# A change to a kernel

A Trainium2 kernel in Tile. Each change is traced through the code before it is run; then its result is given, and at the end why.

## The inputs

From the reference program:

~~~python
D_MODEL = 1024
BATCH = 1
SEQ = 1024
DEPTH = 2
HEAD_DIM = 64
SB_HEADS = 4
MLA_HEADS = 6
MLA_Q_RANK = 256
MLA_KV_RANK = 128
MLA_NOPE = 64
MLA_ROPE = 32
MLA_V = 64
MLA_QK = MLA_NOPE + MLA_ROPE
ROPE_THETA = 10000.0
SW_HEADS = 6
SW_KV_HEADS = 2
WINDOW = 128
REL_BUCKETS = 32
REL_MAX_DIST = 128
BLOCK = 128
D_FF = 2816
CONV_W = 3
EPS = 1e-6
NEG = -1e30
D_MIX = SB_HEADS * HEAD_DIM + MLA_HEADS * MLA_V + SW_HEADS * HEAD_DIM
IN_SPLITS = (SB_HEADS * HEAD_DIM, SB_HEADS * HEAD_DIM, SB_HEADS * HEAD_DIM,
             MLA_Q_RANK, MLA_KV_RANK, MLA_ROPE,
             SW_HEADS * HEAD_DIM, SW_KV_HEADS * HEAD_DIM, SW_KV_HEADS * HEAD_DIM)
D_IN = 3 * SB_HEADS * HEAD_DIM + MLA_Q_RANK + MLA_KV_RANK + MLA_ROPE + (SW_HEADS + 2 * SW_KV_HEADS) * HEAD_DIM
kernel_name = 'hybrid_sb_mla_swa_convffn_block'
~~~

The reference program's inputs, by name, type and shape:

~~~text
x: float32 [1, 1024, 1024]
c: float32 [1, 1024]
positions: int32 [1, 1024]
rel_table: float32 [32, 6]
norm1_g: float32 [2, 1024]
norm2_g: float32 [2, 1024]
w_ada: float32 [2, 1024, 6144]
b_ada: float32 [2, 6144]
w_in: float32 [2, 1024, 1824]
mla_cq_g: float32 [2, 256]
w_uq: float32 [2, 256, 576]
mla_ckv_g: float32 [2, 128]
w_ukv: float32 [2, 128, 768]
mla_qn_g: float32 [2, 96]
mla_kn_g: float32 [2, 96]
sw_qn_g: float32 [2, 64]
sw_kn_g: float32 [2, 64]
sw_sinks: float32 [2, 6]
w_out: float32 [2, 1024, 1024]
w_up: float32 [2, 1024, 5632]
conv_w: float32 [2, 3, 5632]
conv_b: float32 [2, 5632]
w_down: float32 [2, 2816, 1024]
~~~

## The kernel

This version passes the check below. Parts that the changes do not touch are left out, as marked.

~~~python
import math
from contextlib import ExitStack
import numpy as np
import concourse.bass as bass
import concourse.tile as tile
from concourse import bass_utils, mybir
from concourse.masks import make_identity
from concourse._compat import with_exitstack
F32 = mybir.dt.float32
F32R = mybir.dt.float32r
BF16 = mybir.dt.bfloat16
I32 = mybir.dt.int32
# ... lines 13 to 17 left out
P = 128
S = 1024
D = 1024
NB = S // P
KB = D // P
DEPTH = 2
NF = 22
# ... lines 25 to 27 left out
G2 = 11
W5 = 4
WHL = 8
WRAW = 3
HP = 60
LA_M = 3
LA_SB = 1
LA_SW = 2
KA = 4
KN = 1
C_N1, C_N2, C_BADA, C_CW, C_CB = 0, 8, 16, 64, 196
C_CQG, C_CKVG, C_QN, C_KN, C_SQ, C_SK = 240, 242, 243, 244, 245, 246
# ... lines 40 to 43 left out
def hybrid_trunk(ctx, tc, x, cT, pos, rel, w_ada, w_sbqk, w_g3, w_g1, w_g2, w_uq, w_ukv,
# ... lines 45 to 47 left out
    const = ctx.enter_context(tc.tile_pool(name="const", bufs=1))
    sml = ctx.enter_context(tc.tile_pool(name="sml", bufs=2))
    big = ctx.enter_context(tc.tile_pool(name="big", bufs=G4))
    wp = ctx.enter_context(tc.tile_pool(name="wp", bufs=WHL))
# ... lines 52 to 54 left out
    def g4(shape, dt=F32, name="g"):
        return big.tile(shape, dt, tag="g4", name=name)
    def g2(shape, dt=F32, name="h"):
        return big.tile(shape, dt, tag="g2", bufs=G2, name=name)
    def w5(shape, dt=F32, name="w"):
        return big.tile(shape, dt, tag="w5", bufs=W5, name=name)
    def psA(name="pa"):
        return ps.tile([P, S], F32, tag="A", bufs=1, name=name)
    def psB(name="pb"):
        return ps.tile([P, 512], F32, tag="B", bufs=3, name=name)
    def psD(name="pd"):
        return ps.tile([P, 512], F32, tag="D", bufs=3, name=name)
    def mm(o, lh, rh, start, stop):
        pe.matmul(o, lh, rh, start=start, stop=stop)
    def mm3(o, lh, rh, first, last):
        mm(o, lh[0], rh[0], first, False)
        mm(o, lh[0], rh[1], False, False)
        mm(o, lh[1], rh[0], False, last)
    def f(ap):
        return ap.bitcast(F32)
    ident = const.tile([P, P], F32, name="ident")
# ... lines 76 to 84 left out
    for n, (step, base, cm) in enumerate(((-1, -1, 1), (-1, 0, 1), (1, 0, -1))):
# ... lines 86 to 108 left out
    for b in range(NB):
        t = g4([P, D], name=f"xin{b}")
        nc.sync.dma_start(t[:], x[b * P:(b + 1) * P, :])
        xin.append(t)
# ... lines 113 to 116 left out
    ang = g2([P, NB, 16], name="ang")
    kk = g2([P, NB, 16], name="kk")
# ... lines 119 to 125 left out
    for dst, shift in ((sinT, 0.0), (cosT, 0.25)):
# ... lines 127 to 135 left out
        last_silu.append(act.activation(dst[:], dst[:], AF.Sin))
# ... lines 137 to 139 left out
    x0 = dtile([KB, P, S], F32, "x0")
    x1 = [dtile([KB, P, 512], F32, f"x1_{X}") for X in range(2)]
    LX = [(l, X) for l in range(DEPTH) for X in range(2)]
# ... lines 143 to 149 left out
    d_mix = {(l, X, fb): dtile([P, 2, 512], F32R, f"dmix{l}{X}{fb}") for l, X in LX for fb in range(KB)}
    def dma(o, i):
        o, i = (t.bitcast(F32) if t.dtype == F32R else t for t in (o, i))
        nc.sync.dma_start(o, i)
# ... lines 154 to 161 left out
    def after(ins, prev):
        for p in prev:
            tc.add_manual_dep(ins.ins, p.ins.name, mybir.DependencyInfo(
                mybir.DependencyClass.NoSync, mybir.DependencyReason.DATA), reason="act table order")
    def split_raw(raw, shape, name, lo_eng=None, new=None, prev=()):
        new = new or (lambda n: wp.tile(shape, F32R, tag="whl", name=n))
        hi, lo = new(f"{name}_h"), new(f"{name}_l")
        after(act.copy(hi[:], raw[:]), prev)
        (lo_eng or pool).tensor_tensor(lo[:], raw[:], f(hi[:]), op=ALU.subtract)
        return hi, lo
    def split_w(dram_ap, shape, name, lo_eng=None, new=None):
        raw = wp.tile(shape, F32, tag="wraw", bufs=WRAW, name=f"{name}_r")
        dma(raw[:], dram_ap)
        return split_raw(raw, shape, name, lo_eng, new)
    def junk():
        return sml.tile([P, 256], BF16, tag="junk", bufs=1, name="junk")
    def step(cost, fn, *args):
        return (cost, lambda: fn(*args))
    def run(steps):
        for _, fn in steps:
            fn()
    def merge(main, fill):
        tm, tf = sum(c for c, _ in main), sum(c for c, _ in fill)
        out, i, am, af = [], 0, 0.0, 0.0
        for s in main:
            out.append(s)
            am += s[0]
            while i < len(fill) and af * tm <= tf * am:
                af += fill[i][0]
# ... lines 191 to 215 stand in the diff
            dve.scalar_tensor_tensor(acc[:], raw[:], sil[:, k:k + 1], acc[:],
                                     op0=ALU.mult, op1=ALU.add)
        if k == KB - 1:
            for hf in range(2):
                q = psB(f"adat{l}_{g}_{hf}")
                for j in range(4):
                    jj = hf * 4 + j
                    pe.transpose(q[:, j * P:(j + 1) * P], acc[:, jj * P:(jj + 1) * P], ident[:])
                c0 = g * 8 + hf * 4
                m = mods[l][:, c0:c0 + 4]
                dve.tensor_reduce(m, q[:].rearrange("p (a b) -> p a b", b=P), axis=AX.X, op=ALU.add)
                dve.tensor_tensor(m, m, colt[l][:, C_BADA + c0:C_BADA + c0 + 4], op=ALU.add)
                if g in (1, 4):
                    o = (0 if g == 1 else 8) + hf * 4
                    gcol = (C_N1 if g == 1 else C_N2) + hf * 4
                    dve.scalar_tensor_tensor(amod[l][:, o:o + 4], m, 1.0, colt[l][:, gcol:gcol + 4],
                                             op0=ALU.add, op1=ALU.mult)
    def ada_steps(l, gs):
        return [(0.1, lambda g=g, k=k: ada_step(l, g, k)) for g in gs for k in range(KB)]
# ... lines 235 to 237 left out
    def norm_steps(l, which, X):
        st = {}
        def sums():
            acc = g2([P, 512], name=f"nacc{l}{which}{X}")
            act.activation(acc[:], xsl(X, 0), AF.Square)
            for k in range(1, KB):
                sq = g2([P, 512], name=f"nsq{k}")
                act.activation(sq[:], xsl(X, k), AF.Square)
                dve.tensor_tensor(acc[:], acc[:], sq[:], op=ALU.add)
            q = psB(f"nms{l}{which}{X}")
            for b in range(4):
                mm(q[:, b:b + 1], acc[:, b * P:(b + 1) * P], ones[:, 0:1], True, True)
            v = sml.tile([P, 4], F32, tag="nv", name="nv")
            dve.tensor_scalar(v[:], q[:, 0:4], 1.0 / D, EPS, op0=ALU.mult, op1=ALU.add)
            rsqrt(v[:], 4)
            t = g2([P, 4, P], name="nt")
            dve.tensor_tensor(t[:], ident[:].unsqueeze(1).to_broadcast([P, 4, P]),
                              v[:].unsqueeze(2).to_broadcast([P, 4, P]), op=ALU.mult)
            r = st["r"] = psB(f"nr{l}{which}{X}")
            mm(r[:], ones[:], t[:].rearrange("p a b -> p (a b)"), True, True)
            hs[l, which, X] = ([], [])
        def pair(kp):
            hi = g4([P, 2, 512], F32R, name=f"hh{X}_{kp}")
            lo = g4([P, 2, 512], F32R, name=f"hl{X}_{kp}")
            for j in range(2):
                k = kp * 2 + j
                o = (0 if which == 1 else 8) + k
                a = amod[l][:, o:o + 1]
                o = (0 if which == 1 else 24) + k
                b = mods[l][:, o:o + 1]
                xr = g2([P, 512], name="nxr")
                dve.tensor_tensor(xr[:], xsl(X, k), st["r"][:], op=ALU.mult)
                act.activation(hi[:, j, :], xr[:], AF.Identity, scale=a, bias=b)
                if j:
                    act.activation(xr[:], xr[:], AF.Identity, scale=a, bias=b)
                else:
                    dve.tensor_scalar(xr[:], xr[:], a, b, op0=ALU.mult, op1=ALU.add)
                (dve if j else pool).tensor_tensor(lo[:, j, :], xr[:], f(hi[:, j, :]), op=ALU.subtract)
            hs[l, which, X][0].append(hi)
            hs[l, which, X][1].append(lo)
        return [(1.0, sums)] + [step(0.0, pair, kp) for kp in range(4)]
    def hslice(h, k, c0=0, n=512):
        return (h[0][k // 2][:, k % 2, c0:c0 + n], h[1][k // 2][:, k % 2, c0:c0 + n])
    def combine(o, n, targets, name):
# ... lines 282 to 284 left out
        act.copy(tmp[row0:row0 + 64, :n], o[oth:oth + 64, :n])
        for (_, ap, c, cn) in targets:
            dve.tensor_tensor(ap, o[row0:row0 + 64, c:c + cn], tmp[row0:row0 + 64, c:c + cn], op=ALU.add)
    def mix_out(l, X, fb, src):
        t = g4([P, 2, 512], F32R, name=f"mixo{fb}")
        act.copy(t[:, 0, :], src)
        pool.tensor_tensor(t[:, 1, :], src, f(t[:, 0, :]), op=ALU.subtract)
        dma(d_mix[l, X, fb][:], t[:])
    ropet = {}
    def proj(l, X):
        col, row = colt[l], rowt[l]
        st = {}
# ... lines 297 to 332 left out
        def sb_block(m):
            wh, wl = split_w(w_sbqk[l, m], [P, KB, P], f"wsb{m}", lo_eng=dve if m % 2 else pool)
# ... lines 335 to 421 left out
        def lat_w(g):
# ... lines 423 to 429 left out
        def up_proj(g, b):
            if b == 0:
                st["ssm", g] = sml.tile([P, 4, 6], F32, tag="ssm", name="ssm")
                st["q", g] = w5([P, 4, 3, 96], name=f"q{g}")
                st["k", g] = w5([P, 4, 3, 98], name=f"k{g}")
                pool.memset(st["k", g][:, :, :, 96:98], 1.0)
            if b % 2 == 0:
                st["v", g] = g4([P, 2, 3, P], F32R, name=f"v{g}_{b}")
            ssm = st["ssm", g]
            bs = slice(b * P, (b + 1) * P)
            la = [st["lat", fb] for fb in range(3)]
            q = psB(f"mq{b}_{g}")
            for k in range(2):
                mm3(q[:, :288], (la[k][:, 0, bs], la[k][:, 1, bs]), st["wq", g][k], k == 0, k == 1)
            q3 = q[:, :288].rearrange("p (h d) -> p h d", d=96)
            qd = st["q", g][:, b]
            act.copy(qd, q3)
# ... lines 447 to 449 left out
            kv = psB(f"mkv{b}_{g}")
            mm3(kv[:, :384], (la[2][:, 0, bs], la[2][:, 1, bs]), st["wkv", g], True, True)
            kv3 = kv[:, :384].rearrange("p (h d) -> p h d", d=P)
            kd = st["k", g][:, b, :, 0:64]
            act.copy(kd, kv3[:, :, 0:64])
# ... lines 455 to 458 left out
            act.copy(vd[:, :, 0:64], kv3[:, :, 64:128])
            dve.tensor_tensor(vd[:, :, 64:128], kv3[:, :, 64:128], f(vd[:, :, 0:64]), op=ALU.subtract)
            if b % 2:
                dma(d_mv[l, X, g][:, b - 1:b + 1], st["v", g][:])
        def qk_apply(g):
# ... lines 464 to 469 left out
            ts = slice(X * 4, X * 4 + 4)
# ... lines 471 to 485 left out
        def ml_operand(hd, qk):
            g, r = hd // 3, hd % 3
            src, gcol, nr, dst = ((st["q", g], C_QN, 96, d_mq), (st["k", g], C_KN, 97, d_mk))[qk]
            t = g4([97, 2, 512], F32R, name=f"mop{hd}")
            q = psB(f"mt{hd}_{qk}")
            for b in range(4):
                pe.transpose(q[0:nr, b * P:(b + 1) * P], src[:, b, r, 0:nr], ident[:])
            act.activation(t[0:nr, 0, :], q[0:nr, :], AF.Copy, scale=col[0:nr, gcol:gcol + 1])
            dve.scalar_tensor_tensor(t[0:96, 1, :], q[0:96, :], col[0:96, gcol:gcol + 1], f(t[0:96, 0, :]),
                                     op0=ALU.mult, op1=ALU.subtract)
            d = dst[l, X, hd]
            dma(d[0, 0:nr, :], t[0:nr, 0, :])
            dma(d[1, 0:96, :], t[0:96, 1, :])
        c1, c2, c3, cs = 4.2, 5.1, 3.9, 5.1
        G1 = [step(c1, tm_block, "wg1", w_g1, 416, b, ev1) for b in range(4)]
        G2 = [step(c2, tm_block, "wg2", w_g2, 512, b, ev2) for b in range(4)]
        SB = [step(cs, sb_block, m) for m in range(4)]
        G3 = [step(c3, tm_block, "wg3", w_g3, 384, b, ev3) for b in range(4)]
        lat = [step(0, lat_rstd), step(0, rope_key), step(0, lat_w, 0)]
        lat += [step(0, lat_scale, b) for b in range(4)]
        lat += [step(0.7, lat_transpose, fb) for fb in range(3)]
# ... lines 507 to 513 stand in the diff
        keyt = g4 if X else g2
        mix = {}
        sw = {}
        def sw_load(g):
            q = sw["q", g] = []
            for r in range(3):
                t = g2([P, 512], F32R, name=f"swq{r}{g}")
                dma(t[:], d_sw[l, X, r][g])
                q.append(t)
            k2 = sw["k", g] = g4([P, 640], F32R, name=f"swk{g}")
            kl = sw["kl", g] = g4([64, 640], F32R, name=f"swkl{g}")
            v = sw["v", g] = g4([P, 5, P], F32R, name=f"swv{g}")
            src = [(1, X, slice(P, 640), slice(0, 512))]
            if X:
                src.append((0, 0, slice(0, P), slice(384, 512)))
            for n, Y, ds, ss in src:
                for p in range(2):
                    dma(k2[p * 64:p * 64 + 64, ds], d_sw[l, Y, 3][g, 0:64, ss])
                dma(kl[0:64, ds], d_sw[l, Y, 3][g, 64:128, ss])
                dma(v[:, 1:5] if n else v[:, 0:1], (d_vsw[l, Y][:] if n else d_vsw[l, Y][:, 3:4])[:, :, g, :])
            t = sw["b", g] = g4([P, 3, 256], name=f"bias{g}")
            for r in range(3):
                base = tz[g * 3 + r]
                dma(t[:, r, :], bass.AP(base.tensor, base.offset + 127, [[383, P], [1, 256]]))
            if g == 0:
                for r in range(3):
                    mix[5 + r] = g2([P, 512], name=f"mix{5 + r}")
                ns = sw["ns"] = sml.tile([P, 6], F32, tag="nsink", name="nsink")
                dve.tensor_scalar(ns[:], row[:, R_SINK:R_SINK + 6], -1.0, None, op0=ALU.mult)
        def sw_front(n, g):
            head = X == 0 and n == 0
            k0 = P if head else n * P
            W, bo = (P, P) if head else (256, 0)
            st = psA(f"sw{n}_{g}")
            s = sw["s", n, g] = g4([P, 3, 256], name=f"sws{n}_{g}")
            s3 = st[:, :768].rearrange("p (r k) -> p r k", k=256)
            ks = slice(k0, k0 + 256)
            for r in range(3):
                q_ = sw["q", g][r][:, n * P:(n + 1) * P]
                mm(s3[:, r, :], q_, sw["k", g][:, ks], r != 1, False)
                mm(s3[:, r, :], q_[0:64], sw["kl", g][0:64, ks], False, r != 0)
# ... lines 555 to 558 left out
            with tc.high_priority(HP):
                dve.tensor_tensor(s[:, :, :W], s3[:, :, :W], sw["b", g][:, :, bo:bo + W], op=ALU.add)
                dve.tensor_reduce(m[:], s[:, :, :W], axis=AX.X, op=ALU.max, negate=True)
                dve.tensor_tensor(m[:], m[:], sw["ns"][:, 3 * g:3 * g + 3], op=ALU.min)
                for r in range(3):
                    act.activation(s[:, r, :W], s[:, r, :W], AF.Exp, bias=m[:, r:r + 1],
                                   accum_out=sm[:, r:r + 1])
            dve.tensor_tensor(e[:], sk, m[:], op=ALU.add)
            act.activation(e[:], e[:], AF.Exp)
# ... lines 568 to 596 stand in the diff
            q2 = g2([P, 512], F32R, name=f"sbq{hd}")
            k2 = keyt([P, LK], F32R, name=f"sbk{hd}")
            kl = keyt([64, LK], F32R, name=f"sbkl{hd}")
            v = keyt([P, 4 * (X + 1), P], F32R, name=f"sbv{hd}")
            dma(q2[:], d_sb[l, X, m][r])
            for Y in range(X + 1):
                ys = slice(Y * 512, Y * 512 + 512)
                src = d_sb[l, Y, 2 + m]
                for p in range(2):
                    dma(k2[p * 64:p * 64 + 64, ys], src[r, 0:64])
                dma(kl[:, ys], src[r, 64:128])
                dma(v[:, Y * 4:Y * 4 + 4], d_vsb[l, Y][:, :, hd, :])
            sbo[hd] = (q2, k2, kl, v)
        def sb_front(hd, u):
            q2, k2, kl, _ = sbo[hd]
            pr = []
            for i in (2 * u, 2 * u + 1):
                L = (i + 1) * P
                qs = slice((i - 4 * X) * P, (i - 4 * X) * P + P)
                st = psA(f"sb{hd}_{i}")
                for c in range(0, L, 512):
# ... lines 618 to 620 left out
                    mm(st[:, c:c + nn], q2[:, qs], k2[:, c:c + nn], True, False)
                    mm(st[:, c:c + nn], q2[0:64, qs], kl[:, c:c + nn], False, not diag)
                    if diag:
                        mm(st[:, L - P:L], identb[:], mask_strict[:], False, True)
                w = keyt([P, LK], name=f"sbw{hd}_{i}")
                a = keyt([P, LK], name=f"sba{hd}_{i}")
                with tc.high_priority(HP):
                    act.activation(a[:, :L], st[:, :L], AF.Sigmoid, scale=-1.0)
                    act.activation(w[:, :L], st[:, :L], AF.Sigmoid)
                dve.tensor_tensor_scan(a[:, 0:L][:, ::-1], a[:, 0:L][:, ::-1],
                                       one1[:].to_broadcast([P, L]), 1.0, op0=ALU.mult, op1=ALU.mult)
# ... lines 632 to 668 stand in the diff
            c = (u - 2 * X) * 256
            combine(o, 256, [(r0, mix[fb][r0:r0 + 64, c:c + 256], 0, 256)], name)
# ... lines 671 to 685 stand in the diff
            q = g4([97, 2, 512], F32R, name=f"mlq{hd}")
            kh = keyt([97, LK], F32R, name=f"mlkh{hd}")
            kl = keyt([96, LK], F32R, name=f"mlkl{hd}")
            v = w5([P, 9, P], F32R, name=f"mlv{hd}")
            pool.memset(f(v[:, 8, :]), 1.0)
            dma(q[0:96], d_mq[l, X, hd][:, 0:96, :].rearrange("a p n -> p a n"))
            for Y in range(X + 1):
                ys = slice(Y * 512, Y * 512 + 512)
                dma(kh[:, ys], d_mk[l, Y, hd][0])
                dma(kl[:, ys], d_mk[l, Y, hd][1, 0:96])
                dma(v[:, Y * 4:Y * 4 + 4], d_mv[l, Y, g][:, :, r, :])
            mlo[hd] = (q, kh, kl, v)
        def row_max(hd, i):
# ... lines 699 to 702 left out
            for c in range(0, L, 512):
                sp = psB(f"mm{hd}_{i}")
# ... lines 705 to 707 left out
                mm(sp[:, 0:nn], q[0:96, 0, i * P:(i + 1) * P], kh[0:96, c:c + nn], True, not diag)
                if diag:
                    mm(sp[:, n - P:n], identb[:], mask_causal[:], False, True)
                with tc.high_priority(HP):
                    dve.tensor_reduce(mxs[hd][:, c // 512, i:i + 1], sp[:, :n], axis=AX.X, op=ALU.max)
        def max_row(hd):
            mx = mxs[hd]
            if X:
                dve.tensor_tensor(mx[:, 0], mx[:, 0], mx[:, 1], op=ALU.max)
            q = psB(f"mr{hd}")
            for i in range(4):
# ... lines 719 to 725 stand in the diff
            i0 = max(j - 4 * X, 0)
            c0 = min(i0 * P, 256)
            sp = psB(f"ms{hd}_{j}")
            ks = slice(j * P, (j + 1) * P)
            diag = j >= 4 * X
            mm(sp[:, c0:], kh[:, ks], q[:, 0, c0:], True, False)
            mm(sp[:, c0:], kh[0:96, ks], q[0:96, 1, c0:], False, False)
            mm(sp[:, c0:], kl[:, ks], q[0:96, 0, c0:], False, not diag)
            if diag:
                mm(sp[:, i0 * P:i0 * P + P], identb[:], mask_causalT[:], False, True)
            v0 = i0 * P
            pf = sml.tile([P, 512], F32, tag="pf", bufs=2, name="pf")
            pt = mpt[hd, j] = g4([P, 2, 512], F32R, name="mpt")
            with tc.high_priority(HP):
                act.activation(pf[:, v0:], sp[:, v0:], AF.Exp)
            if j % 2:
                act.copy(pt[:, 0, v0:], pf[:, v0:])
                dve.tensor_tensor(pt[:, 1, v0:], pf[:, v0:], f(pt[:, 0, v0:]), op=ALU.subtract)
            else:
                dve.tensor_copy(pt[:, 0, v0:], pf[:, v0:])
                pool.tensor_tensor(pt[:, 1, v0:], pf[:, v0:], f(pt[:, 0, v0:]), op=ALU.subtract)
        def pv_back(hd, j):
# ... lines 748 to 750 left out
            pt = mpt.pop((hd, j))
            v = mlo[hd][3]
            vv = bass.AP(v.tensor, v.offset + j * P, [list(v.ap[0]), [(8 - j) * P, 2], [1, P]])
            for i in range(max(j - 4 * X, 0), 4):
                for part in range(2):
                    mm(o[:, i * 256:(i + 1) * 256], pt[:, part, i * P:(i + 1) * P], vv,
                       j == 0 and part == 0 and i % 2 == 0,
                       j == 4 * X + i and part == 1 and i % 2 == 1)
        def pv_out(hd):
            if hd % 2 == 0:
                mixtm[hd // 2] = g2([P, 4, P], name=f"mixtm{hd}")
            mt = mixtm[hd // 2]
            o4 = mo.pop(hd)[:].rearrange("p (a b) -> p a b", b=256)
            rs = sml.tile([P, 4], F32, tag="rs4", bufs=2, name="rs4")
            dve.reciprocal(rs[:], o4[:, :, 128])
            tmp = sml.tile([P, 4, 64], F32, tag="otmp", name="otm")
            act.copy(tmp[:], o4[:, :, 64:128])
            dve.tensor_tensor(tmp[:], o4[:, :, 0:64], tmp[:], op=ALU.add)
            dve.tensor_tensor(mt[:, :, (hd % 2) * 64:(hd % 2) * 64 + 64], tmp[:],
                              rs[:].unsqueeze(2).to_broadcast([P, 4, 64]), op=ALU.mult)
            if hd % 2:
                fb = 2 + hd // 2
                q = psB(f"mxt{fb}")
                for j in range(4):
                    pe.transpose(q[:, j * P:(j + 1) * P], mt[:, j, :], ident[:])
# ... lines 776 to 803 stand in the diff
        def load():
            xt[X] = []
            for kp in range(4):
                t = g4([P, 2, 512], name=f"x_{l}_{X}_{kp}")
                src = x0[2 * kp:2 * kp + 2, :, X * 512:X * 512 + 512] if l == 0 else x1[X][2 * kp:2 * kp + 2]
                dma(t[:], src.rearrange("k p n -> p k n"))
                xt[X].append(t)
        def weights(m):
            if m < KB:
# ... lines 813 to 819 stand in the diff
            weights(m + 1)
            wh, wl = st["w"].pop(m)
            q = psD(f"wo{m}")
            for n, k in enumerate(order):
                t = st["mix"][k]
                mm3(q[:], (wh[:, k, :], wl[:, k, :]), (t[:, 0, :], t[:, 1, :]), n == 0, n == KB - 1)
            dve.scalar_tensor_tensor(xsl(X, m), q[:], gate1[:, m:m + 1], xsl(X, m), op0=ALU.mult, op1=ALU.add)
        return [step(0, load), step(0, weights, 0)], [step(0, load_mix)] + [step(5.1, block, m) for m in range(KB)]
    def ffn(l):
        col = colt[l]
        gate2 = mods[l][:, 40:48]
        ups_all, done, wts = [], [], {}
        def up_w(n):
            if n < len(ups_all):
                (fi, X), gv = ups_all[n]
                key = fi, gv, n if n and ups_all[n - 1] != ((fi, 1 - X), gv) else n - 1
                if key not in wts:
                    wts[key] = split_w(w_up[l, gv * NF + fi], [P, KB, P], f"wu{fi}_{gv}")
                return wts[key]
        def up(n, cv):
            wh, wl = up_w(n)
            up_w(n + 1)
            e, gv = ups_all[n]
            fi, X = e
            mb = gv * NF + fi
            h = hs[l, 2, X]
            q = psD(f"up{fi}_{gv}")
            for k in range(KB):
                mm3(q[:], (wh[:, k, :], wl[:, k, :]), hslice(h, k), k == 0, k == KB - 1)
            c = cv[e, gv] = g2([P, 512], name=f"cv{fi}_{gv}")
            cw = [col[:, C_CW + j * 44 + mb:C_CW + j * 44 + mb + 1] for j in range(3)]
            act.activation(c[:], q[:], AF.Identity, scale=cw[2], bias=col[:, C_CB + mb:C_CB + mb + 1])
            dve.scalar_tensor_tensor(c[:, 1:], q[:, :511], cw[1], c[:, 1:], op0=ALU.mult, op1=ALU.add)
            dve.scalar_tensor_tensor(c[:, 2:], q[:, :510], cw[0], c[:, 2:], op0=ALU.mult, op1=ALU.add)
            if X == 0:
                dve.tensor_copy(ubound[:, mb, :], q[:, 510:512])
# ... lines 856 to 871 stand in the diff
                if fi not in wd:
                    wd[fi] = split_w(w_down[l, fi * P:(fi + 1) * P, :], [P, D], f"wd{fi}")
        def down(g, ents, wd, X, m):
            use = [e for e in g if e[1] == X]
            ms = slice(m * P, (m + 1) * P)
            q = psD(f"dn{X}_{m}")
# ... lines 878 to 901 stand in the diff
    def emit_out(X, b):
        t = g4([P, D], name=f"outt{b}")
        for kh in range(2):
            q = psD(f"outp{b}_{kh}")
            for k in range(4):
                pe.transpose(q[:, k * P:(k + 1) * P], xsl(X, kh * 4 + k)[:, b * P:(b + 1) * P], ident[:])
            (dve.tensor_copy if kh else act.copy)(t[:, kh * 512:kh * 512 + 512], q[:])
        bb = X * 4 + b
        dma(out[bb * P:(bb + 1) * P, :], t[:])
    def spill(X):
        for kp in range(4):
            dma(x1[X][2 * kp:2 * kp + 2].rearrange("k p n -> p k n"), xt[X][kp][:])
    ubound = const.tile([P, 44, 2], F32, name="ubound")
    def bias_tables():
        relt = g2([33, 6], name="relt")
        dve.memset(relt[32:33, :], 1.0)
        dma(relt[0:32, :], rel)
        oht = g2([33, 384], name="oht")
        dma(oht[:], onehot)
        rep = g4([33, 6, P], name="rep")
        dve.tensor_copy(rep[:], relt[:].unsqueeze(2).to_broadcast([33, 6, P]))
        for h in range(6):
            q = psB(f"tzp{h}")
            mm(q[:, :384], rep[:, h, :], oht[:], True, True)
            t = g2([P, 384], name="tz")
            act.copy(t[:], q[:, :384])
            dma(tz[h], t[:])
    def first_weights():
        raws = []
        for kp in range(4):
            raw = wp.tile([P, 2, 416], F32, tag="wraw", bufs=WRAW, name=f"wg1{kp}_r") if kp < WRAW else g4([P, 2, 416], name="wg1_r")
            dma(raw[:], w_g1[0, kp * 256:(kp + 1) * 256, :].rearrange("(k p) n -> p k n", p=P))
# ... lines 934 to 941 stand in the diff
        if b < 4:
            t = w5([P, KB, P], name="xT0")
            t = [t[:, 0:4], t[:, 4:8]]
        else:
            t = [g2([P, 4, P], name="xT0")[:] for _ in range(2)]
        act.activation(sqj[:], xin[b][:], AF.Square, accum_out=xss[:, b:b + 1])
        for kh in range(2):
            q = psD(f"xtp{b}_{kh}")
            for k in range(4):
                kk_ = kh * 4 + k
                pe.transpose(q[:, k * P:(k + 1) * P], xin[b][:, kk_ * P:(kk_ + 1) * P], ident[:])
            spl = act.copy(t[kh], q[:].rearrange("p (k n) -> p k n", n=P))
            dma(x0[kh * 4:kh * 4 + 4, :, b * P:(b + 1) * P].rearrange("k p n -> p k n"), t[kh])
# ... lines 955 to 959 left out
    for e in first[:8]:
        ada_step(0, *e[:2], raw=e[2])
    w1_first = [split_raw(raw, [P, 2, 416], f"wg1{kp}", pool, prev=[spl]) for kp, raw in enumerate(w1_raw)]
    for e in first[8:]:
        ada_step(0, *e[:2], raw=e[2])
    def first_half(X):
        hs[0, 1, X] = his, los = [], []
        def pair(kp):
            hi = g4([P, 2, 512], F32R, name=f"hh{X}_{kp}")
            lo = g4([P, 2, 512], F32R, name=f"hl{X}_{kp}")
            for j in range(2):
                k = kp * 2 + j
                q = psB(f"xn{k}_{X}")
                for b in range(4):
                    pe.transpose(q[:, b * P:(b + 1) * P], xin[X * 4 + b][:, k * P:(k + 1) * P], ident[:])
                a, b_ = amod[0][:, k:k + 1], mods[0][:, k:k + 1]
                xr = g2([P, 512], name="nxr")
# ... lines 977 to 981 left out
                (dve if j else pool).tensor_tensor(lo[:, j, :], xr[:], f(hi[:, j, :]), op=ALU.subtract)
            his.append(hi)
            los.append(lo)
        return [step(1.5, pair, kp) for kp in range(4)]
    NP_ = KA + KN
    for l in range(DEPTH):
        if l == 0:
            run(first_half(0))
            n1B = first_half(1)
            ada = ada_steps(0, range(2, 6))
        else:
            n1B = norm_steps(l, 1, 1)
            ada = []
        pA, pB = proj(l, 0), proj(l, 1)
        mA, mB = mixers(l, 0), mixers(l, 1)
# ... lines 997 to 1017 stand in the diff
        if l + 1 < DEPTH:
            spill(0)
            run(merge(fB[19:] + tail, norm_steps(l + 1, 1, 0)))
            spill(1)
        else:
            run(merge(fB[19:] + tail, [step(1.2, emit_out, 0, b) for b in range(4)]))
# ... lines 1024 to 1028 left out
def _layout(inp):
# ... lines 1030 to 1032 left out
    o["cT"] = A("c")[0].reshape(KB, P).T
# ... lines 1034 to 1038 left out
    part = [w_in[:, :, sp[i]:sp[i + 1]] for i in range(9)]
# ... lines 1040 to 1042 left out
    o["w_sbqk"] = mblocks(np.concatenate([part[0], part[1]], 2))
    o["w_g3"] = np.concatenate([part[2], part[8]], 2)
    o["w_g1"] = np.concatenate([part[3], part[4], part[5]], 2)
    swq = part[6].reshape(DEPTH, D, 2, 3, 64).transpose(0, 1, 3, 2, 4).reshape(DEPTH, D, 384)
    o["w_g2"] = np.concatenate([swq, part[7]], 2)
# ... lines 1048 to 1054 left out
    cb = lambda v: v.reshape(DEPTH, -1, P).transpose(0, 2, 1)
# ... lines 1056 to 1058 left out
    o["cols"] = np.concatenate(
        [cb(A("norm1_g")), cb(A("norm2_g")), cb(A("b_ada")),
         cb(A("conv_w")[:, 0]), cb(A("conv_w")[:, 1]), cb(A("conv_w")[:, 2]), cb(A("conv_b")),
         cb(A("mla_cq_g")), cb(A("mla_ckv_g")), pad96(A("mla_qn_g")), pad96(A("mla_kn_g")),
# ... lines 1063 to 1081 left out
def kernel(**inputs):
# ... lines 1083 to 1086 left out
    for n in _ORDER:
        a = lay[n]
        arrays[f"in_{n}_dram"] = a
        args.append(nc.dram_tensor(f"in_{n}_dram", a.shape, mybir.dt.from_np(a.dtype), kind="ExternalInput").ap())
# ... lines 1091 to 1095 left out
~~~

## The check

Each version is built for the chip and then run in the instruction-level simulator with its race detector on. The run must end, and the outputs must be finite and agree with the reference within bounds. A version can fail by a data race, a semaphore race, a deadlock, NaN or inf, wrong values, a read of memory that it has not written, or a refusal by the build. The simulator fills memory that was never written with NaN and refuses most reads of bytes that still belong to an earlier tile. Tile gives a tile its slot at its first write; tiles of one tag take their slots in the order in which the code first writes them, while other ready work may be reordered; a deadlock over slots is found when the kernel is built.

## Change 1, to the kernel above

~~~diff
--- before.py
+++ after.py
@@ -191,25 +191,30 @@
                 out.append(fill[i])
                 i += 1
         return out + fill[i:]
-    def pipeline(units, front, back, ahead, cf, cb):
-        out = [step(cf, front, *u) for u in units[:ahead]]
-        for n, un in enumerate(units):
-            if n + ahead < len(units):
-                out.append(step(cf, front, *units[n + ahead]))
-            out.append(step(cb, back, *un))
+    def pipeline(units, stages):
+        out = []
+        for t in range(len(units) + max(lag for _, lag, _ in stages)):
+            for fn, lag, c in stages:
+                if 0 <= t - lag < len(units):
+                    out.append(step(c, fn, *units[t - lag]))
         return out
+    def spread(base, fill, i0, i1):
+        i0, i1 = max(i0, 0), max(i1, 0)
+        return base[:i0] + [x for i in range(i0, i1 + 1) for x in
+                            [s for n, s in enumerate(fill) if i0 + n * (i1 - i0) // max(len(fill), 1) == i] + base[i:i + 1]] + base[i1 + 1:]
     mods = [const.tile([P, 48], F32, name=f"mods{l}") for l in range(DEPTH)]
     amod = [const.tile([P, 16], F32, name=f"amod{l}") for l in range(DEPTH)]
     ada_acc = {}
     def ada_load(l, g, k, own):
         raw = (g4([P, 1024], name=f"ada{l}_{g}_{k}") if own else
+               wp.tile([P, 1024], F32, tag="whl", name=f"ada{l}_{g}_{k}") if own is False else
                wp.tile([P, 1024], F32, tag="wraw", bufs=WRAW, name=f"ada{l}_{g}_{k}"))
         dma(raw[:], w_ada[l, k * P:(k + 1) * P, g * 1024:(g + 1) * 1024])
         return raw
-    def ada_step(l, g, k, own=False, raw=None):
+    def ada_step(l, g, k, own=None, raw=None):
         raw = raw or ada_load(l, g, k, own)
         if k == 0:
-            acc = ada_acc[g] = (g4 if l == 0 else w5)([P, 1024], name=f"adac{l}_{g}")
+            acc = ada_acc[g] = g4([P, 1024], name=f"adac{l}_{g}")
             dve.tensor_scalar(acc[:], raw[:], sil[:, 0:1], None, op0=ALU.mult)
         else:
             acc = ada_acc[g]
@@ -507,7 +512,7 @@
         ups = [[step(1.3, up_proj, g, b) for b in range(4)] + [step(0, qk_apply, g)] for g in range(2)]
         ops = [[step(0.8, ml_operand, 3 * g + r, qk) for r in range(3) for qk in range(2)] for g in range(2)]
         sw = [step(0, sw_rstd)] + [step(0.7, sw_operand, r) for r in range(4)]
-        return G1, G2, SB + G3, sw, lat + ups[0] + [step(0, lat_w, 1)], ops[0] + ups[1] + ops[1]
+        return G1, G2, G3 + SB, sw, lat + ups[0] + [step(0, lat_w, 1)], ops[0] + ups[1] + ops[1]
     def mixers(l, X):
         col, row = colt[l], rowt[l]
         LK = 512 * (X + 1)
@@ -568,29 +573,34 @@
             dve.tensor_tensor(sm[:], sm[:], e[:], op=ALU.add)
             dve.reciprocal(sm[:], sm[:])
             pool.tensor_tensor(s[:, :, :W], s[:, :, :W], sm[:].unsqueeze(2).to_broadcast([P, 3, W]), op=ALU.mult)
-        def sw_back(n, g):
-            head = X == 0 and n == 0
-            nk = 1 if head else 2
-            rs = slice(g * 64, g * 64 + 64)
+        def sw_mid(n, g):
             s = sw.pop(("s", n, g))
-            o = psB(f"swo{n}_{g}")
-            for kx in range(nk):
+            sw["p", n, g] = []
+            for kx in range(1 if X == 0 and n == 0 else 2):
                 tp = psB(f"swp{n}_{g}_{kx}")
                 for r in range(3):
                     pe.transpose(tp[:, r * P:(r + 1) * P], s[:, r, kx * P:(kx + 1) * P], ident[:])
                 pt = g4([P, 2, 384], F32R, name="swpt")
                 act.copy(pt[:, 0, :], tp[:, :384])
                 dve.tensor_tensor(pt[:, 1, :], tp[:, :384], f(pt[:, 0, :]), op=ALU.subtract)
-                vv = sw["v", g][:, n + kx + (1 if head else 0), :]
+                sw["p", n, g].append(pt)
+        def sw_back(n, g):
+            rs = slice(g * 64, g * 64 + 64)
+            o = psB(f"swo{n}_{g}")
+            pts = sw.pop(("p", n, g))
+            for kx, pt in enumerate(pts):
+                vv = sw["v", g][:, n + 2 - len(pts) + kx, :]
                 for part in range(2):
-                    mm(o[:, :384], vv, pt[:, part, :], kx == 0 and part == 0, kx == nk - 1 and part == 1)
+                    mm(o[:, :384], vv, pt[:, part, :], kx == 0 and part == 0, kx == len(pts) - 1 and part == 1)
             combine(o, 384, [(g * 64, mix[5 + r][rs, n * P:(n + 1) * P], r * P, P) for r in range(3)],
                     f"sw{n}_{g}")
             if (n, g) == (3, 1):
                 for r in range(3):
                     mix_out(l, X, 5 + r, mix[5 + r][:])
-        SW = pipeline([(n, g) for g in range(2) for n in range(4)], sw_front, sw_back, LA_SW, 0.7, 1.0)
-        SW = [step(0, sw_load, 0)] + SW[:6] + [step(0, sw_load, 1)] + SW[6:]
+        SW = pipeline([(n, g) for g in range(2) for n in range(4)],
+                      [(sw_front, 0, 0.7), (sw_mid, LA_SW, 0.5), (sw_back, LA_SW + 1, 0.6)])
+        SW0 = [step(0, sw_load, 0)]
+        SW = SW[:5] + [step(0, sw_load, 1)] + SW[5:]
         sbo, sb_p = {}, {}
         def sb_load(hd):
             m, r = hd // 2, hd % 2
@@ -632,37 +642,42 @@
                 pool.tensor_tensor(w[:, :L - 1], w[:, :L - 1], a[:, 1:L], op=ALU.mult)
                 pr.append(w)
             sb_p[hd, u] = pr
-        def sb_back(hd, u):
-            p0, p1 = sb_p.pop((hd, u))
+        sb_t, sb_o = {}, {}
+        def sb_mid(hd, u, j):
+            p0, p1 = sb_p[hd, u]
+            last = j == u
+            name = f"sb{hd}_{u}_{j}"
+            tp = psB(f"t_{name}")
+            pt = sb_t[hd, u, j] = g4([P, 2, 512], F32R, name=f"pt_{name}")
+            if not last:
+                order = [(2 * j, 0), (2 * j, 1), (2 * j + 1, 0), (2 * j + 1, 1)]
+                c0 = 0
+            else:
+                order = [None, (2 * j + 1, 1), (2 * j, 0), (2 * j, 1)]
+                c0 = P
+                sb_p.pop((hd, u))
+            for c, e in enumerate(order):
+                if e is not None:
+                    src = (p0, p1)[e[1]]
+                    pe.transpose(tp[:, c * P:(c + 1) * P], src[:, e[0] * P:(e[0] + 1) * P], ident[:])
+            if last:
+                pool.memset(f(pt[:, :, 0:P]), 0.0)
+            act.copy(pt[:, 0, c0:], tp[:, c0:])
+            dve.tensor_tensor(pt[:, 1, c0:], tp[:, c0:], f(pt[:, 0, c0:]), op=ALU.subtract)
+        def sb_back(hd, u, j):
             v = sbo[hd][3]
             name = f"sb{hd}_{u}"
-            o = psB(f"o_{name}")
-            first = True
-            for j in range(u + 1):
-                last = j == u
-                tp = psB(f"t_{name}_{j}")
-                pt = g4([P, 2, 512], F32R, name=f"pt_{name}_{j}")
-                if not last:
-                    order = [(2 * j, 0), (2 * j, 1), (2 * j + 1, 0), (2 * j + 1, 1)]
-                    c0 = 0
-                    kbs = (2 * j, 2 * j + 1)
-                else:
-                    order = [None, (2 * j + 1, 1), (2 * j, 0), (2 * j, 1)]
-                    c0 = P
-                    kbs = (2 * j + 1, 2 * j)
-                for c, e in enumerate(order):
-                    if e is not None:
-                        src = (p0, p1)[e[1]]
-                        pe.transpose(tp[:, c * P:(c + 1) * P], src[:, e[0] * P:(e[0] + 1) * P], ident[:])
-                if last:
-                    pool.memset(f(pt[:, :, 0:P]), 0.0)
-                act.copy(pt[:, 0, c0:], tp[:, c0:])
-                dve.tensor_tensor(pt[:, 1, c0:], tp[:, c0:], f(pt[:, 0, c0:]), op=ALU.subtract)
-                for i, kb in enumerate(kbs):
-                    for part in range(2):
-                        mm(o[:, 0:256], v[:, kb, :], pt[:, part, i * 256:(i + 1) * 256], first,
-                           last and i == 1 and part == 1)
-                        first = False
+            if j == 0:
+                sb_o[hd, u] = psB(f"o_{name}")
+            o = sb_o[hd, u]
+            pt = sb_t.pop((hd, u, j))
+            last = j == u
+            for i, kb in enumerate((2 * j + 1, 2 * j) if last else (2 * j, 2 * j + 1)):
+                for part in range(2):
+                    mm(o[:, 0:256], v[:, kb, :], pt[:, part, i * 256:(i + 1) * 256], j == i == part == 0,
+                       last and i == 1 and part == 1)
+            if not last:
+                return
             fb, r0 = hd // 2, (hd % 2) * 64
             if fb not in mix:
                 mix[fb] = g2([P, 512], name=f"mix{fb}")
@@ -671,15 +686,19 @@
             if hd % 2 and u == 2 * X + 1:
                 mix_out(l, X, fb, mix[fb][:])
         units = [(hd, u) for hd in range(4) for u in (2 * X, 2 * X + 1)]
-        SB = pipeline(units, sb_front, sb_back, LA_SB, 1.0 + X, 1.5 + 2 * X)
-        loads = [step(0, sb_load, hd) for hd in range(4)]
-        out = []
-        for n, s in enumerate(SB):
-            if n in (1, 5, 9):
-                out.append(loads[1 + n // 4])
-            out.append(s)
-        SW = SW[:-4] + loads[:1] + SW[-4:]
-        SB = out
+        SB = [step(1.0 + X, sb_front, *units[i]) for i in range(LA_SB)]
+        lag = []
+        for n, (hd, u) in enumerate(units):
+            if n in (0, 2, 4):
+                SB.append(step(0, sb_load, 1 + n // 2))
+            if n + LA_SB < len(units):
+                SB.append(step(1.0 + X, sb_front, *units[n + LA_SB]))
+            for j in range(u + 1):
+                SB.append(step(0.4, sb_mid, hd, u, j))
+                SB += lag
+                lag = [step(0.5, sb_back, hd, u, j)]
+        SB += lag
+        SW = SW[:-4] + [step(0, sb_load, 0)] + SW[-4:]
         mlo, mxs, mo, mixtm, mpt = {}, {}, {}, {}, {}
         def ml_load(hd):
             g, r = hd // 3, hd % 3
@@ -719,7 +738,7 @@
                 pe.transpose(q[0:1, i * P:(i + 1) * P], mx[:, 0, i:i + 1], ident[:])
             act.activation(mlo[hd][0][96:97, 0, :], q[0:1, :], AF.Copy, scale=-1.0)
         def head_front(hd):
-            return ([step(0, ml_load, hd)] if hd else []) + ([step(0.3 + 0.25 * X, row_max, hd, i) for i in range(4)] +
+            return ([step(0.3 + 0.25 * X, row_max, hd, i) for i in range(4)] +
                     [step(0.2, max_row, hd)])
         def pv_front(hd, j):
             q, kh, kl, _ = mlo[hd]
@@ -776,28 +795,28 @@
                 t = g4([P, 2, 512], F32R, name=f"mixo{fb}")
                 act.copy(t[:, 0, :], q[:])
                 dve.tensor_tensor(t[:, 1, :], q[:], f(t[:, 0, :]), op=ALU.subtract)
-                dma(d_mix[l, X, fb][:], t[:])
+                if fb < 4:
+                    dma(d_mix[l, X, fb][:], t[:])
+                else:
+                    last_mix[X] = t
         nj = 4 * X + 4
         allseq = [(hd, j) for hd in range(6) for j in range(nj)]
         fronts = [step(0.5, pv_front, *e) for e in allseq]
-        SB = SB[:-4] + [step(0, ml_load, 0)] + SB[-4:]
-        ML = head_front(0) + fronts[:LA_M]
-        for hd in range(6):
-            steps = []
-            for j in range(nj):
-                n = hd * nj + j
-                main = []
-                if n + LA_M < len(fronts):
-                    main.append(fronts[n + LA_M])
-                main.append(step(0.8, pv_back, hd, j))
-                if j == nj - 1:
-                    main.append(step(0.3, pv_out, hd))
-                steps.append(main)
-            fill = head_front(hd + 1) if hd < 5 else []
-            cut = nj - LA_M
-            ML += merge([s for m_ in steps[:cut] for s in m_], fill)
-            ML += [s for m_ in steps[cut:] for s in m_]
-        return SW, SB, ML
+        pv = []
+        for n, e in enumerate(allseq):
+            if n + LA_M < len(allseq):
+                pv.append(fronts[n + LA_M])
+            pv.append(step(0.8, pv_back, *e))
+            if e[1] == nj - 1:
+                pv.append(step(0.3, pv_out, e[0]))
+        per = 2 * nj + 1
+        for hd in range(5, 0, -1):
+            i1 = hd * per - 2 * LA_M - 3
+            pv = spread(pv, head_front(hd), i1 - 8, i1)
+            pv = spread(pv, [step(0, ml_load, hd)], i1 - 12, i1 - 12)
+        SB = SB[:-6] + [step(0, ml_load, 0)] + SB[-6:]
+        return SW0, SW, SB, head_front(0) + fronts[:LA_M] + pv
+    last_mix = {}
     def out_proj(l, X):
         st = {"w": {}, "mix": {}}
         gate1 = mods[l][:, 16:24]
@@ -813,7 +832,8 @@
                 st["w"][m] = split_w(w_out[l, m], [P, KB, P], f"wo{m}", lo_eng=dve if m % 2 else pool)
         order = (5, 6, 7, 0, 1, 2, 3, 4)
         def load_mix():
-            for fb in order:
+            st["mix"][4] = last_mix[X]
+            for fb in order[:-1]:
                 t = st["mix"][fb] = g4([P, 2, 512], F32R, name=f"mixi{fb}")
                 dma(t[:], d_mix[l, X, fb][:])
         def block(m):
@@ -856,16 +876,18 @@
             else:
                 dve.scalar_tensor_tensor(c[:, 0:2], ubound[:, mb, :], cw[0], c[:, 0:2], op0=ALU.mult, op1=ALU.add)
                 dve.scalar_tensor_tensor(c[:, 0:1], ubound[:, mb, 1:2], cw[1], c[:, 0:1], op0=ALU.mult, op1=ALU.add)
-        def glu(g, cv, ents):
+        def glu(g, cv, ents, joint):
             for e in g:
                 act.activation(cv[e, 0][:], cv[e, 0][:], AF.Silu)
-            for e in g:
+            if joint:
+                pair = [w5([P, 2, 512], F32R, name=f"a{g[0][0]}") for _ in range(2)]
+            for n, e in enumerate(g):
                 v = cv[e, 1]
                 dve.tensor_tensor(v[:], cv[e, 0][:], v[:], op=ALU.mult)
-                ah = g2([P, 512], F32R, name=f"ah{e[0]}")
-                al = g2([P, 512], F32R, name=f"al{e[0]}")
-                act.copy(ah[:], v[:])
-                pool.tensor_tensor(al[:], v[:], f(ah[:]), op=ALU.subtract)
+                ah, al = ([t[:, n] for t in pair] if joint else
+                          [g2([P, 512], F32R, name=f"a{e[0]}")[:] for _ in range(2)])
+                act.copy(ah, v[:])
+                pool.tensor_tensor(al, v[:], f(ah), op=ALU.subtract)
                 ents[e] = ah, al
         def down_w(g, wd):
             for fi, _ in g:
@@ -878,24 +900,31 @@
             for n, e in enumerate(use):
                 wh, wl = wd[e[0]]
                 ah, al = ents[e]
-                mm3(q[:], (wh[:, ms], wl[:, ms]), (ah[:], al[:]), n == 0, n == len(use) - 1)
+                mm3(q[:], (wh[:, ms], wl[:, ms]), (ah, al), n == 0, n == len(use) - 1)
             dve.scalar_tensor_tensor(xsl(X, m), q[:], gate2[:, m:m + 1], xsl(X, m), op0=ALU.mult, op1=ALU.add)
         def downs(g, ents):
             wd = {}
             Xs = sorted({e[1] for e in g})
-            c = 0.65 * len(g) / len(Xs)
+            c = 1.3
             return [step(0, down_w, g, wd)] + [step(c, down, g, ents, wd, X, m) for X in Xs for m in range(KB)]
         pend = []
         def group(g):
-            joint = g[0][1] != g[1][1]
+            joint = len(g) == 4
             n0 = len(ups_all)
             cv, ents = {}, {}
-            ups_all.extend([(e, gv) for gv in range(2) for e in g] if joint else
-                           [(e, gv) for e in g for gv in range(2)])
-            ups = [step(5.1, up, n0 + i, cv) for i in range(4)]
+            if joint:
+                ups_all.extend((e, gv) for h2 in (g[:2], g[2:]) for gv in range(2) for e in h2)
+            else:
+                ups_all.extend((e, gv) for e in g for gv in range(2))
+            ups = [step(5.1, up, n0 + i, cv) for i in range(2 * len(g))]
+            if joint:
+                ups.insert(4, step(0, glu, g[:2], cv, ents, True))
+                ups.append(step(0, glu, g[2:], cv, ents, True))
+            else:
+                ups.append(step(0, glu, g, cv, ents, False))
             prev = pend.pop() if pend else []
             pend.append(downs(g, ents))
-            return ups[:1] + prev[:1] + ups[1:2] + prev[1:] + ups[2:] + [step(0, glu, g, cv, ents)]
+            return ups[:1] + prev[:1] + ups[1:2] + prev[1:] + ups[2:]
         def flush():
             return pend.pop()
         return group, flush, up_w
@@ -934,8 +963,7 @@
             raws.append(raw)
         return raws
     w1_raw = first_weights()
-    first = [(g, k, ada_load(0, g, k, True)) for k in range(KB) for g in (0, 1)][:14]
-    first += [(g, 7, None) for g in (0, 1)]
+    first = [(g, k, ada_load(0, g, k, k >= 4)) for k in range(KB) for g in (0, 1)]
     sqj = g4([P, D], BF16, name="xsq")
     xss = sml.tile([P, NB], F32, tag="xss", bufs=1, name="xss")
     for b in range(NB):
@@ -997,21 +1025,20 @@
         oA, oB = out_proj(l, 0), out_proj(l, 1)
         group, flush, up_w = ffn(l)
         fA = [s for p in range(NP_) for s in group([(2 * p, 0), (2 * p + 1, 0)])]
-        fJ = [s for fi in range(2 * NP_, NF) for s in group([(fi, 0), (fi, 1)])]
+        fJ = [s for fi in range(2 * NP_, NF, 2) for s in group([(fi + i, X) for i in range(2) for X in range(2)])]
         fB = [s for p in range(NP_) for s in group([(2 * p, 1), (2 * p + 1, 1)])]
         tail = flush()
         main = pA[0] + ([step(0, bias_tables)] if l == 0 else []) + merge(pA[1] + pA[2], pA[4])
         run(merge(main, ada[:12]))
-        run(merge(pA[5] + pA[3], n1B))
+        run(merge(pA[3] + mA[0] + pA[5], n1B))
         main = pB[0] + pB[1] + merge(pB[2], pB[3])
-        run(merge(merge(main, mA[0] + mA[1] + mA[2]), ada[12:]))
-        run(oA[0])
-        run(merge(oA[1], mB[0]))
-        run(merge(norm_steps(l, 2, 0), pB[4] + pB[5]))
+        att = merge(mA[1] + mA[2] + mA[3], ada[12:])
+        run(merge(main[:-2], att) + oA[0] + mB[0] + main[-2:])
+        run(merge(oA[1], pB[4]))
+        run(merge(norm_steps(l, 2, 0), merge(pB[5], mB[1])))
         nw = len(fA) * KA // NP_
-        run(merge(fA[:nw], mB[1] + mB[2]))
-        run(oB[0])
-        run(merge(oB[1], []))
+        run(merge(fA[:nw - 3], mB[2] + mB[3]) + oB[0] + fA[nw - 3:nw])
+        run(oB[1])
         run(merge(fA[nw:], norm_steps(l, 2, 1)))
         run(merge(fJ, ada_steps(1, range(6)) if l == 0 else []))
         run(fB[:19])
~~~

### Trace

1. The diff, in order:
   - `pipeline` becomes a list of (fn, lag, cost), and `spread` is new. `ada_load` may use tag `whl`, and `adac` moves to `g4`.
   - `proj` returns `G3 + SB` in place of `SB + G3`.
   - `sw_back` splits into `sw_mid` and `sw_back`. `SW0` holds `sw_load(0)`.
   - `sb_back` splits into `sb_mid` and `sb_back` per j, using tag `B` and `g4` tiles.
   - ML loads and fronts are placed by `spread`. `mixers` returns four lists.
   - `fb == 4` stays in SBUF through `last_mix`.
   - `glu` gets joint pairs in tag `w5`, and joint groups have four entries.
   - The first ada loads use `whl` for k < 4 and `g4` for k ≥ 4.
   - The main loop reorders runs, among them `run(merge(main[:-2], att) + oA[0] + mB[0] + main[-2:])`.

2. First ada loads: k = 0..3 with g = 0, 1 gives 8 tiles in `whl`, and WHL = 8. `for e in first[:8]` consumes exactly those 8 before `w1_first`, whose four `split_raw` calls write 8 `whl` tiles. Does any of the splits wait on a raw with no reader? `w1_raw` is loaded in `wraw` and one `g4`, and each `whl` raw has its multiply before it. Closed.

3. SW pipeline, lags 0, 2, 3. By hand: f0, f1, f2, m0, f3, m1, b0, f4. Inserting at 5 puts `sw_load(1)` after f3 and before m1. f4 is (0, 1), the first unit with g = 1, so `sw["q", 1]` exists. The last `sw_back` pops `("p", n, g)`, which `sw_mid` appended a trip earlier. For head units `len(pts)` is 1, so the index is n + 1; otherwise it is n + kx. Both equal the old expression.

4. SB units. For X = 0, units are u = 0, 1. `sb_mid` pops `sb_p` only at j == u. A back lags one mid, and `sb_t` is written by that earlier mid. `j == i == part == 0` is true only for the first matmul, so the start flag matches the removed `first`. Transposes of the next mid go to another tag `B` tile, and two live tiles never share a bank. For the last j, column block 0:P of `tp` stays unwritten, but the copies start at c0 = P and the memset fills `pt`. Closed.

5. ML `spread`. With X = 0, nj = 4 and per = 9. For hd = 1, i1 = 9 - 6 - 3 = 0, so the fill goes to index 0 and the load is then inserted ahead of it. The first `pv_front(hd, 0)` stands at hd * per - 7, and i1 is hd * per - 9, so `max_row` precedes it. For hd = 5, i1 = 36, the front at 38 follows. Working downward keeps the lower indices valid. Closed.

6. `last_mix[X]` is set in `pv_out(5)`, fb = 4. `load_mix` stands in `oA[1]`, which runs after `att`. For X = 1 it is in `oB[1]`, after `mB[3]`. Writer before reader in both.

7. Joint `glu`: two `w5` tiles per half, four per group, W5 = 4. The downs of a group come in the next group's first slots (`prev`), before `ups.insert(4, ...)` runs the next `glu`: `ups[:1] + prev[:1] + ups[1:2] + prev[1:] + ups[2:]`. So the readers of the four tiles are issued before the new writes. At the switch into fB, non-joint tiles use `g2`. Closed.

8. The cut `main[-2:]`. Which two steps are these? `main = pB[0] + pB[1] + merge(pB[2], pB[3])`. pB[2] is G3 (4 × 3.9) then SB (4 × 5.1), tm = 36.0. pB[3] is `sw_rstd` (0) and `sw_operand` r = 0..3 (0.7 each), tf = 2.8. The fill test is `af * tm <= tf * am`.
   - am = 3.9: rstd, then op0 enter, af = 0.7. Next needs 25.2, has 10.9.
   - am = 7.8: 21.8, no. am = 11.7: 32.8, op1 enters, af = 1.4, next needs 50.4.
   - am = 15.6: 43.7, no. am = 20.7: 58.0, op2 enters, af = 2.1, next needs 75.6.
   - am = 25.8: 72.2, no. am = 30.9: 86.5, op3 enters. am = 36: fill empty.

   The tail is therefore SB2, `sw_operand(3)`, SB3, and `main[-2:]` is [`sw_operand(3)`, `sb_block(3)`].

9. What does `mB[0]` read? It is `SW0`, that is `sw_load(0)` with X = 1. It runs `dma(t[:], d_sw[l, X, r][g])` for r = 0..2, and with Y = X = 1 `dma(k2[p * 64:p * 64 + 64, ds], d_sw[l, Y, 3][g, 0:64, ss])` and the `kl` load from `[g, 64:128, ss]`. So it reads all four of `d_sw[l, 1, 0..3]`. `sw_operand`'s body is left out, but four calls face four buffers 0..3, and nothing printed besides them can fill these. Whichever buffer the fourth call fills, `sw_load(0)` reads it.

10. Does anything order the write first? The run list places `mB[0]` before `main[-2:]`. Tile derives dependencies from code order: the read comes first, so the later write is at most a write-after-read successor of the load. No semaphore would make the load wait for data issued afterwards. The buffers are keyed by (l, X), as the reads `d_sw[l, Y, 3]` show, so at l = 0 no earlier trip filled the X = 1 tile. The removed line ran `main` whole and only later `merge(oA[1], mB[0])`, which kept every operand ahead of the load.

11. The A half: `run(merge(pA[3] + mA[0] + pA[5], n1B))` has all of pA[3] before `mA[0]`, and G3 of A, which holds the SW values, ran in the previous run. It is sound there. For X = 1, G3 values also precede, since the last G3 stands ahead of the cut. Only the fourth operand is late.

12. Weighing. The early read of the fourth `d_sw[0, 1, ·]` is fixed by program order, so it occurs on every schedule. It is a read of DRAM that nothing has written under that name. It could surface as NaN in the scores if the simulator let the DMA carry the fill, but the read of unwritten memory comes before that. The left-out body of `sw_operand` is the remaining doubt. The forecast is a read of never-written memory.

Verdict before the run: it reads memory that it has not written, or goes out of bounds (chance of passing: 7 in 100).

### Result

The version produced NaN or inf.

~~~text
NonfiniteError: dsw013_184 has 32768 nan elements, 100%
~~~

## Trying a fix

Steps 8 to 10 found this. `dsw013` is likely `d_sw[0, 1, 3]`; 32768 = 64 × 512 is one `k2` source in `sw_load(0)`. The new cut leaves `sw_operand(3)` behind `mB[0]`. It must precede that load; after `att` leaves the merge unchanged.

~~~diff
--- before.py
+++ after.py
@@ -1034,5 +1034,5 @@
         main = pB[0] + pB[1] + merge(pB[2], pB[3])
         att = merge(mA[1] + mA[2] + mA[3], ada[12:])
-        run(merge(main[:-2], att) + oA[0] + mB[0] + main[-2:])
+        run(merge(main[:-2], att) + main[-2:-1] + oA[0] + mB[0] + main[-1:])
         run(merge(oA[1], pB[4]))
         run(merge(norm_steps(l, 2, 0), merge(pB[5], mB[1])))
~~~

All four operands now precede `mB[0]`, so Tile sees the DRAM writes first and the load waits for them. `sb_block(3)` stays behind it; its data is read only from `mB[2]` on. The merge with `att` keeps its proportions, no tile is added, and the sources of `sw_operand(3)` free earlier. A changed slot order or a later fault hidden by the NaN stop remains possible, but looks the lesser weight. Chance of passing: 85 in 100.

The patched version passed the check.

The pass confirms that one `sw_operand` step ahead of `mB[0]` suffices; the patched version was not run on a chip. The patch cures the order. `sw_load(0)` no longer precedes that operand, while `sb_block(3)` stays behind it as in the change. That its data is read later, and that the operand's sources free earlier, rests on left-out bodies. Cutting at `main[:-1]` and `main[-1:]` is another place, untested.

## Why change 1 failed

For the bytes it reads, a load in straight code like this depends only on writes traced before it: Tile can make a later write wait for an earlier read, but here it does not by itself make an earlier read wait for a later write. Before the change, the line that ran `main` whole before `mB[0]` kept every writer ahead of the load.

A chip would be harmed too: the load would take whatever bytes the DRAM held, and nothing reloads them before the X = 1 attention uses them (not run).

The trace in hindsight. The fault was found before the run, but the forecast kind was wrong. Steps 8 to 10 decided it, and their recount of the merge holds.

Step 12 is false where it says "the read of unwritten memory comes before that": the check reported the read of the DRAM tensor as `NonfiniteError`, so NaN is what it meets first.

Step 9 rested on the left-out body of `sw_operand`. The message bears it out by naming index 3, likely the buffer of the fourth call. The patched version passed with that order alone mended, so no second fault was hidden behind it in the check.

Step 5 is inexact where it says that working downward keeps the lower indices valid. For X = 0 the load of hd = 5 goes in at index 24, within the range 19 to 27 used for hd = 4, so the entries from there on shift by one. `max_row` of hd = 4 still precedes its first front.

To carry over. When a load is moved forward in the code order, check that every write whose bytes it is meant to read is still traced before it. Where a merged step list is cut by position, such as `main[-2:]`, work the merge out by its costs to see which steps fall in the tail. Here the read of a DRAM tile that had never been written was reported as NaN.
